# A change to a kernel

A Trainium2 kernel in Tile. Each change is traced through the code before it is run; then its result is given, and at the end why.

## The inputs

From the reference program:

~~~python
D_MODEL = 1024
BATCH = 1
SEQ = 256
DEPTH = 1
N_MIXERS = 2
EPS = 1e-6
ATT_Q_HEADS = 16
ATT_KV_HEADS = 4
ATT_GROUP = ATT_Q_HEADS // ATT_KV_HEADS
ATT_HEAD_DIM = 64
WINDOW = 128
ATT_BLOCK = 128
REL_BUCKETS = 32
REL_MAX_DIST = 128
RET_HEADS = 4
RET_QK_DIM = D_MODEL // RET_HEADS
RET_V_DIM = 2 * RET_QK_DIM
RET_CHUNK = 128
ROPE_BASE = 10000.0
FFN_HIDDEN = -(-8 * D_MODEL // (3 * 256)) * 256
DEPTH_2 = 2
GRID_W = 64
CTX_LEN = 256
LN_EPS = 1e-5
HEAD_DIM = 64
N_HEADS_A = D_MODEL // (2 * HEAD_DIM)
V_DIM = 2 * HEAD_DIM
QK_W = N_HEADS_A * 2 * HEAD_DIM
V_W = N_HEADS_A * V_DIM
ATTN_OUT = V_W
ATTN_SCALE = HEAD_DIM ** -0.5
Q_BLOCK = 128
ROPE_AXIS_PAIRS = HEAD_DIM // 4
CHUNK = 128
SGU_GROUPS = 4
SGU_W = D_MODEL // 2
SGU_GC = SGU_W // SGU_GROUPS
AB_IN = 2 * QK_W + V_W + 2 * SGU_W
AB_OUT = ATTN_OUT + SGU_W
AB_SPLITS = [QK_W, 2 * QK_W, 2 * QK_W + V_W, 2 * QK_W + V_W + SGU_W]
POOL_WINDOWS = (2, 4, 8, 16)
N_POOL_GROUPS = len(POOL_WINDOWS)
P_HEADS = 8
def setup_inputs(seed=0):
    out = dict(first_inputs(seed))
    for name, value in second_inputs(seed + 1).items():
        if name != "x":
            out[name + "_2"] = value
    return out
def setup_inputs(seed=0):
    import zlib
    import numpy as np
    out = dict(_drawn_inputs(seed))
    spreads = {}
    factors = {'att_sink': 64.0,
     'mix_norm_pre': 3.535,
     'mix_norm_post': 2.702,
     'ffn_norm_post': 3.246,
     'ada_b_2': 2.995,
     'diff_lam_2': 5.476,
     'diff_norm_g_2': 23.652,
     'sgu_ln_g_2': 22.225,
     'sgu_ln_b_2': 45.488,
     'sgu_b_2': 7.431,
     'pool_scale_2': 4.878}
    for name, (base, spread) in spreads.items():
        noise = np.random.default_rng([zlib.crc32(name.encode()), seed]).standard_normal(out[name].shape)
        drawn = base * np.exp(spread * noise) if base else spread * noise
        out[name] = __import__('jax').numpy.asarray(drawn.astype(out[name].dtype))
    for name, factor in factors.items():
        out[name] = (out[name] * factor).astype(out[name].dtype)
    return out
~~~

## The kernel

This version passes the check below. Parts that the changes do not touch are left out, as marked.

~~~python
import math
from contextlib import ExitStack
import numpy as np
import concourse.bass as bass
import concourse.tile as tile
from concourse import mybir
from concourse._compat import with_exitstack
F32 = mybir.dt.float32
F32R = mybir.dt.float32r
F16 = mybir.dt.float16
I32 = mybir.dt.int32
U32 = mybir.dt.uint32
AF = mybir.ActivationFunctionType
OP = mybir.AluOpType
AX = mybir.AxisListType.X
P = 128
D = 1024
KD = 8
NTOK = 256
FFT = 22
# ... lines 21 to 24 left out
NEG = -3.0e38
GSC = 16384.0
PAIRS = [(a, 16 // (a + 1)) for a in range(16)]
NCAND = sum(n for _, n in PAIRS)
C_MPRE, C_MPOST, C_FPRE, C_FPOST = 0, 8, 16, 24
C_AB1, C_AB2 = 32, 80
# ... lines 31 to 35 left out
@with_exitstack
def tile_two_blocks(ctx: ExitStack, tc: tile.TileContext, t: dict, taps=None):
    nc = tc.nc
# ... lines 39 to 52 stand in the diff
    p_dr = ctx.enter_context(tc.tile_pool(name="dr", bufs=1, space=bass.MemoryType.DRAM))
    def tap(name, src, view=None):
        if name in taps:
            nc.sync.dma_start(out=taps[name] if view is None else view(taps[name]), in_=src)
    def tap_acc(name, acc):
        if name in taps:
            for i in range(4):
                y = s1(512)
                nc.vector.tensor_copy(out=y, in_=acc[i])
                tap(name, y, lambda a, i=i: a[i // 2 * P:i // 2 * P + P, i % 2 * 512:i % 2 * 512 + 512])
    def mm(shape):
        n = int(np.prod(shape[1:]))
        b = ps_mm.tile([P, 512], F32, tag="mm", name="mm")
        v = b[:, 0:n]
        if len(shape) == 3:
            v = v.rearrange("p (a b) -> p a b", b=shape[2])
        return v
    def acc_tile():
        return [mm([P, 512]) for _ in range(4)]
    def t4(n=1024, dt=F32):
        b = p_t4.tile([P, 1024], F32, tag="t4", name="t4")
        if dt != F32:
            b = b.bitcast(dt)
        return b[:, 0:n]
# ... lines 77 to 81 left out
    def big(dt=F32):
        return p_big.tile([P, 4096], dt, tag="big", name="big")
    def big_T(dt, n=16):
        b = big(dt).rearrange("p (k n) -> p k n", n=NTOK)
# ... lines 86 to 92 stand in the diff
    nc.sync.dma_start(out=c_row, in_=t["c"].partition_broadcast(P))
    nc.sync.dma_start(out=cols, in_=t["cols"])
    nc.sync.dma_start(out=kst, in_=t["kst"])
# ... lines 96 to 111 left out
    def load(src, shape=None):
        r = p_raw.tile([P, 1024], F32, tag="raw", name="raw")
        v = r if shape is None else r.rearrange(shape[0], **shape[1])
        nc.sync.dma_start(out=v, in_=src)
        return r
    def split(r, lo_eng=None):
        hi = p_hi.tile([P, 1024], F32R, tag="hi", name="hi")
        lo = p_lo.tile([P, 1024], F32R, tag="lo", name="lo")
        nc.scalar.activation(out=hi, in_=r, func=AF.Copy)
        (lo_eng or nc.vector).tensor_tensor(out=lo, in0=r, in1=hi.bitcast(F32), op=OP.subtract)
        return hi, lo
    def hilo(src, hi, lo, lo_eng=None):
        nc.scalar.activation(out=hi, in_=src, func=AF.Copy)
        (lo_eng or nc.vector).tensor_tensor(out=lo, in0=src, in1=hi.bitcast(F32), op=OP.subtract)
    def mm3(out, pairs):
        n = len(pairs)
        for i, (sh, sl, mh, ml) in enumerate(pairs):
# ... lines 129 to 131 left out
    def gemm_t(out, wh, wl, hT):
        wh = wh.rearrange("p (k c) -> p k c", c=P)
        wl = wl.rearrange("p (k c) -> p k c", c=P)
        mm3(out, [(wh[:, k, :], wl[:, k, :], hT[0][:, k, :], hT[1][:, k, :]) for k in range(KD)])
    def gemm_n(acc, sT, wh, wl, first, last):
        sh, sl = sT
        for hf in range(2):
            o = acc[hf * 2:hf * 2 + 2]
            w = [slice(c * 512, c * 512 + 512) for c in range(2)]
            tk = slice(hf * P, hf * P + P)
            for c in range(2):
                nc.tensor.matmul(o[c], lhsT=sh[:, tk], rhs=wh[:, w[c]], start=first, stop=False)
            for c in range(2):
                nc.tensor.matmul(o[c], lhsT=sh[:, tk], rhs=wl[:, w[c]], start=False, stop=False)
            for c in range(2):
                nc.tensor.matmul(o[c], lhsT=sl[:, tk], rhs=wh[:, w[c]], start=False, stop=last)
    def silu_row(row):
        nc.scalar.activation(out=row, in_=row, func=AF.Silu)
        return row
    mods = [const.tile([P, 48], F32, name=f"mod{i}") for i in range(4)]
    def ada(w, row, mod, bcol, chunks):
        for j in chunks:
            r = load(w[j])
            nc.vector.scalar_tensor_tensor(out=r, in0=r, scalar=1.0, in1=row, op0=OP.mult, op1=OP.mult,
                                           accum_out=mod[:, j:j + 1])
            if j % 8 == 7:
                s = slice(j - 7, j + 1)
                nc.vector.tensor_tensor(out=mod[:, s], in0=mod[:, s], in1=cols[:, bcol + j - 7:bcol + j + 1],
                                        op=OP.add)
            yield
    pending = []
    def pump(n):
        while n > 0 and pending:
            try:
                next(pending[0])
                n -= 1
            except StopIteration:
                pending.pop(0)
    def drain():
        pump(10 ** 6)
    def row_of(col8):
        out = t4()
        for q in range(2):
            b = mm([P, 4, P])
            for i in range(4):
                nc.tensor.matmul(b[:, i, :], lhsT=col8[:, q * 4 + i:q * 4 + i + 1].to_broadcast([P, P]), rhs=ident,
# ... lines 178 to 185 stand in the diff
        o = p_sm.tile([P, 8], F32, tag="c8", name="c8")
        nc.vector.tensor_tensor(out=o, in0=a, in1=b, op=OP.mult)
        return o
    def fold(sc, sh, g=None, b=None):
        s = p_sm.tile([P, 8], F32, tag="c8", name="c8")
        if g is None:
            nc.vector.tensor_scalar(out=s, in0=sc, scalar1=1.0, scalar2=None, op0=OP.add)
            return s, sh
        nc.vector.scalar_tensor_tensor(out=s, in0=sc, scalar=1.0, in1=g, op0=OP.add, op1=OP.mult)
        if b is None:
            return s, sh
        o = p_sm.tile([P, 8], F32, tag="c8", name="c8")
        nc.vector.scalar_tensor_tensor(out=o, in0=sc, scalar=1.0, in1=b, op0=OP.add, op1=OP.mult)
        nc.vector.tensor_tensor(out=o, in0=o, in1=sh, op=OP.add)
        return s, o
    def to_T(src, sc, sh, dst, tapname=None):
        for q in range(4):
            b = mm([P, 2, NTOK])
            for i in range(2):
                dc = q * 2 + i
                for hf in range(2):
                    nc.tensor.transpose(b[:, i, hf * P:hf * P + P], src[:, hf, dc * P:dc * P + P], ident)
            f = s1(512).rearrange("p (a b) -> p a b", b=NTOK)
            for i in range(2):
                dc = q * 2 + i
                nc.vector.tensor_scalar(out=f[:, i, :], in0=b[:, i, :], scalar1=sc[:, dc:dc + 1],
                                        scalar2=sh[:, dc:dc + 1], op0=OP.mult, op1=OP.add)
            if tapname:
                tap(tapname, f, lambda a, q=q: a[:, q * 2:q * 2 + 2, :])
            s = slice(q * 2, q * 2 + 2)
            hilo(f, dst[0][:, s, :], dst[1][:, s, :])
        return dst
# ... lines 218 to 225 stand in the diff
            nc.scalar.activation(out=s1(512), in_=chunks[i], func=AF.Square, accum_out=ss[:, i:i + 1])
        s4 = ss.rearrange("p (a b) -> p a b", b=2)
        r = sm(2)
        nc.vector.tensor_tensor(out=r, in0=s4[:, :, 0], in1=s4[:, :, 1], op=OP.add)
        rsqrt(r, r, EPS, 1.0 / D)
        return r
    def chunks_of(x):
        return [x[:, i // 2, (i % 2) * 512:(i % 2) * 512 + 512] for i in range(4)]
    def rms_nat(src, dst):
        r = rms_scale(chunks_of(src))
# ... lines 236 to 242 stand in the diff
            tmp = s1(512)
# ... lines 244 to 250 stand in the diff
                tmp = s1(512)
                nc.vector.tensor_tensor(out=tmp, in0=acc[i], in1=grow[:, (i % 2) * 512:(i % 2) * 512 + 512], op=OP.mult)
                nc.vector.scalar_tensor_tensor(out=xc[i], in0=xc[i], scalar=ALPHA, in1=tmp, op0=OP.mult, op1=OP.add)
            mv = ln_stats(X[:, hf, :])
            nc.vector.tensor_scalar(out=n_out[:, hf, :], in0=X[:, hf, :], scalar1=mv[0], scalar2=mv[1],
                                    op0=OP.subtract, op1=OP.mult)
        for hf in range(2):
            tmp = t4()
            nc.gpsimd.tensor_tensor(out=tmp, in0=n_out[:, hf, :], in1=lgrow, op=OP.mult)
            nc.gpsimd.tensor_tensor(out=X[:, hf, :], in0=tmp, in1=lbrow, op=OP.add)
    def ln_stats(src):
        n = src.shape[-1]
        k = n // 512
        st = p_sm.tile([P, 2, 6], F32, tag="st", name="st")
        for i in range(k):
            nc.vector.bn_stats(out=st[:, i, :], in_=src[:, i * 512:i * 512 + 512])
# ... lines 267 to 271 left out
    crow = silu_row(c_row)
    mod1 = mods[0]
    for _ in ada(t["ada1"], crow, mod1, C_AB1, range(0, 16)):
        pass
    rb = const.tile([32, 16], F32, name="rb")
    nc.sync.dma_start(out=rb, in_=t["rel_bias"])
    oh = t4(512)
    nc.sync.dma_start(out=oh[0:32, :], in_=t["relhot"][0:32, :])
    msk = t4(512)
    nc.sync.dma_start(out=msk[0:16, :], in_=t["relhot"][32:48, :])
    b = mm([P, 512])
    nc.tensor.matmul(b[0:16, :], lhsT=rb, rhs=oh[0:32, :], start=True, stop=True)
    nc.vector.tensor_tensor(out=msk[0:16, :], in0=b[0:16, :], in1=msk[0:16, :], op=OP.add)
    btab = p_dr.tile([16, 512], F32, name="btab")
    nc.sync.dma_start(out=btab, in_=msk[0:16, :])
    biases = [big()[:, 0:8 * 384].rearrange("p (h k) -> p h k", k=384) for _ in range(2)]
    bt = btab[:, :]
    for i in range(2):
        nc.sync.dma_start(out=biases[i], in_=bass.AP(tensor=bt.tensor, offset=bt.offset + 8 * i * 512,
# ... lines 291 to 300 stand in the diff
    kT = B2[:, 2048:2560].rearrange("p (j n) -> p j n", n=NTOK)
    vR = B2[:, 2560:3072].rearrange("p (s c) -> p s c", c=NTOK)
    kv = B2[:, 3072:4096].rearrange("p (s c) -> p s c", c=512)
    acc = [mm([P, 512]) for _ in range(2)]
    for k2 in range(4):
        wh, wl = split(load(t["att_kv"][k2]))
        for kk in range(2):
            k = k2 * 2 + kk
            w = slice(kk * 512, kk * 512 + 512)
            for hf in range(2):
                o = acc[hf]
                tk = slice(hf * P, hf * P + P)
                nc.tensor.matmul(o, lhsT=hT[0][:, k, tk], rhs=wh[:, w], start=(k == 0), stop=False)
                nc.tensor.matmul(o, lhsT=hT[0][:, k, tk], rhs=wl[:, w], start=False, stop=False)
                nc.tensor.matmul(o, lhsT=hT[1][:, k, tk], rhs=wh[:, w], start=False, stop=(k == 7))
    for hf in range(2):
        nc.scalar.activation(out=kv[:, hf, :], in_=acc[hf], func=AF.Copy)
    b = mm([P, 2, NTOK])
    for j in range(2):
        for hf in range(2):
            nc.tensor.matmul(b[:, j, (1 - hf) * P:(2 - hf) * P], lhsT=kv[:, hf, j * P:j * P + P], rhs=rev,
                             start=True, stop=True)
    nc.scalar.activation(out=kT, in_=b, func=AF.Copy)
    b = mm([P, 2, NTOK])
# ... lines 325 to 331 stand in the diff
        nc.scalar.activation(out=qT[:, j, :], in_=b, func=AF.Copy, scale=0.125)
    oTh, oTl = big_T(F32R, 8)
    pT_all = big()
    pT_buf = [pT_all[:, 512 * i:512 * i + 512].rearrange("p (s q) -> p s q", q=NTOK) for i in range(8)]
    st = {}
    def a_scores(u):
# ... lines 338 to 340 left out
        pr = slice(64 * par, 64 * par + 64)
        sk = sink[:, head:head + 1]
        b = mm([P, 2, NTOK])
        for hf in range(2):
            nc.tensor.matmul(b[:, hf, :], lhsT=qT[pr, j, hf * P:hf * P + P], rhs=kT[pr, kt, :], start=True, stop=True)
        lg = s1(512).rearrange("p (s q) -> p s q", q=NTOK)
        for hf in range(2):
# ... lines 348 to 354 left out
        for hf in range(2):
# ... lines 356 to 361 left out
        for hf in range(2):
# ... lines 363 to 365 left out
    def a_transpose(u):
        lg = st.pop(("p", u))
        b = mm([P, 2, NTOK])
# ... lines 369 to 372 left out
        nc.scalar.activation(out=pT, in_=b, func=AF.Copy)
        st["t", u] = pT
    def a_values(u):
        j, par = divmod(u, 2)
        pT = st.pop(("t", u))
        if par == 0:
            st["o", j] = mm([P, NTOK])
        o = st["o", j]
        kvh = 2 * (j // 4) + par
        for s in range(2):
            nc.tensor.matmul(o[64 * par:64 * par + 64, :], lhsT=vR[:, s, kvh * 64:kvh * 64 + 64], rhs=pT[:, s, :],
# ... lines 384 to 392 stand in the diff
            a_values(u - 3)
        pump(1)
    acc = acc_tile()
    for k in range(8):
        wh, wl = split(load(t["att_o"][k]))
        gemm_n(acc, (oTh[:, k, :], oTl[:, k, :]), wh, wl, k == 0, k == 7)
# ... lines 399 to 410 stand in the diff
    c2_row = CB[:, 2048:3072]
    cc_row = CB[:, 3072:4096]
    nc.sync.dma_start(out=c2_row, in_=t["c_2"].partition_broadcast(P))
    crow2 = silu_row(c2_row)
    nc.sync.dma_start(out=cc_row, in_=t["c_ctx"].partition_broadcast(P))
    ccrow = silu_row(cc_row)
    mod2, mod3, modc = mods[1], mods[2], mods[3]
    pending.append(ada(t["ada2"][0], crow2, mod2, C_AB2, range(0, 16)))
    pending.append(ada(t["ada2"][0], ccrow, modc, C_AB2, range(0, 16)))
    pending.append(ada(t["ada2"][0], crow2, mod2, C_AB2, range(16, 48)))
    uh, ul = big_T(F32R)[0], big_T(F32R)[0]
    uh2, ul2 = big_T(F32R, 8)
    uT = [(uh[:, j, :], ul[:, j, :]) if j < 16 else (uh2[:, j - 16, :], ul2[:, j - 16, :]) for j in range(FFT)]
    for j in range(FFT):
        b = mm([P, 2, NTOK])
        for s in range(2):
            wh, wl = split(load(t["ffn_in"][s * FFT + j]))
            gemm_t(b[:, s, :], wh, wl, hT)
        a = s1()
        nc.scalar.activation(out=a, in_=b[:, 0, :], func=AF.Silu)
# ... lines 431 to 447 stand in the diff
    to_T(cx, sc, sh, cT)
    sc, sh = fold(mod2[:, 8:16], mod2[:, 0:8])
    hT = to_T(X, sc, sh, hT_tiles(), "ab_hx")
    lamv = t4(256)
# ... lines 452 to 461 left out
    QB = big()
    qT = QB[:, 0:2048].rearrange("p (h n) -> p h n", n=NTOK)
    gv = QB[:, 2048:3072].rearrange("p (s c) -> p s c", c=512)
# ... lines 465 to 479 stand in the diff
        nc.vector.tensor_tensor(out=tb[:, 1], in0=a, in1=sn, op=OP.mult)
        nc.vector.tensor_tensor(out=r3[:, :, 0, :], in0=a, in1=cs, op=OP.mult)
# ... lines 482 to 485 left out
    def nat_T(r, dst):
        bt = mm([P, 4, P])
# ... lines 488 to 502 stand in the diff
                w = slice(kk * 512, kk * 512 + 512)
                for (s, hf, o) in srcs:
                    tk = slice(hf * P, hf * P + P)
# ... lines 506 to 511 stand in the diff
                rope_T(o4[hf], hf, qT[:, q4:q4 + 4, hf * P:hf * P + P])
        elif gidx < 4:
# ... lines 514 to 520 stand in the diff
            for i in range(4):
                nc.scalar.activation(out=vA[:, (i + 2) % 4, gidx % 2 * 512:gidx % 2 * 512 + 512], in_=o4[i],
                                     func=AF.Copy)
# ... lines 524 to 536 stand in the diff
                                op1=OP.mult)
        nc.gpsimd.tensor_tensor(out=gv[:, hf, :], in0=gv[:, hf, :], in1=lg_row[:, 0:512], op=OP.mult)
        nc.gpsimd.tensor_tensor(out=gv[:, hf, :], in0=gv[:, hf, :], in1=lg_row[:, 512:1024], op=OP.add)
        b = mm([P, 4, P])
        for g in range(4):
            nc.tensor.matmul(b[:, g, :], lhsT=sws[:, g, :], rhs=gv[:, hf, g * P:g * P + P], start=True, stop=True)
        for g in range(4):
            nc.vector.scalar_tensor_tensor(out=gu[:, hf, g * P:g * P + P], in0=b[:, g, :],
                                           scalar=cols[:, C_SGUB + g:C_SGUB + g + 1],
                                           in1=gu[:, hf, g * P:g * P + P], op0=OP.add, op1=OP.mult)
    for g2 in range(2):
        b = mm([P, 2, NTOK])
        for i in range(2):
# ... lines 550 to 557 stand in the diff
        h, hf = divmod(u, 2)
        dn = sm(2)
        e2 = t4()
        e = [e2[:, 0:512], e2[:, 512:1024]]
        for m in range(2):
            b = mm([P, 512])
            pr = slice(64 * m, 64 * m + 64)
# ... lines 565 to 575 left out
    def d_transpose(u):
        p = st.pop(("p", u))
        bt = mm([P, 4, P])
        for s in range(4):
            nc.tensor.transpose(bt[:, s, :], p[:, s * P:s * P + P], ident)
        aT = rp[u % 4].rearrange("p (s q) -> p s q", q=P)
        nc.scalar.activation(out=aT, in_=bt, func=AF.Copy)
        st["t", u] = aT
    def d_values(u):
        h, hf = divmod(u, 2)
        aT = st.pop(("t", u))
        if hf == 0:
            st["o", h] = mm([P, 2, P])
# ... lines 589 to 604 left out
    def d_out(h):
        on = st.pop(("n", h))
        b = mm([P, NTOK])
        for z in range(2):
# ... lines 609 to 653 stand in the diff
            g = e2 // 8
            b = mm([P, 2, NTOK])
            for i in range(2):
                wh, wl = split(load(t["u"][li, e2 * 2 + i]), lo_eng)
# ... lines 658 to 677 stand in the diff
            ti4 = tif.rearrange("p (h z) k -> p h z k", z=2)
            nc.vector.tensor_scalar(out=ti4[:, :, 0, :], in0=ti4[:, :, 0, :], scalar1=float(P), scalar2=None,
# ... lines 680 to 683 left out
            for a in range(9):
                for (dst, src, eng) in ((cs, tv4, nc.vector), (ci, ti4, nc.gpsimd)):
                    if a < 8:
                        n = PAIRS[a][1]
                        eng.tensor_tensor(out=dst[:, :, off:off + n], in0=src[:, :, 1, 0:n],
                                          in1=src[:, :, 0, a:a + 1].to_broadcast([P, 16, n]), op=OP.add)
                    else:
                        n = 8
                        eng.tensor_tensor(out=dst[:, :, off:off + n], in0=src[:, :, 0, 8:16],
# ... lines 693 to 700 stand in the diff
                nc.vector.max_index(out=bp[:, h, 0:8], in_max=bs[:, h, 0:8], in_values=s)
                nc.vector.match_replace(out=s, in_to_replace=bs[:, h, 0:8], in_values=s, imm_value=NEG)
                nc.vector.max(out=bs[:, h, 8:16], in_=s)
                nc.vector.max_index(out=bp[:, h, 8:16], in_max=bs[:, h, 8:16], in_values=s)
                if h % 2 == 1:
                    yield
            bpf = qh_flat[:, 2560:2816].rearrange("p (h k) -> p h k", k=16)
            nc.vector.tensor_copy(out=bpf, in_=bp)
            idx = qh_flat[:, 2816:3072].rearrange("p (h k) -> p h k", k=16)
            for h in range(16):
# ... lines 711 to 716 left out
                if h % 2 == 1:
                    yield
            ii = bp.rearrange("p h k -> p (h k)")
            iu = ti.rearrange("p r k -> p (r k)")
# ... lines 721 to 726 left out
            nc.vector.tensor_tensor(out=gt, in0=bs, in1=bs[:, :, 0:1].to_broadcast([P, 16, 16]), op=OP.subtract)
# ... lines 728 to 733 left out
            yield
# ... lines 735 to 752 left out
        def g_block(c, n0):
            sl = slice(n0, n0 + 8)
            def v(q):
                return pk16[:, q, sl].rearrange("p (a n) -> p a n", n=4).unsqueeze(2)
            o = t4(2048, F16)
            o2 = o[:, 0:1024].rearrange("p (a i n) -> p a i n", a=2, n=4)
            o1 = o[:, 1024:1536].rearrange("p (a i n) -> p a i n", a=2, n=4)
            oh_ = o[:, 1536:2048].rearrange("p (a i n) -> p a i n", a=2, n=4)
            nc.vector.tensor_tensor(out=o2, in0=v(1).to_broadcast([P, 2, P, 4]),
                                    in1=iota4.unsqueeze(1).to_broadcast([P, 2, P, 4]), op=OP.is_equal)
            nc.vector.tensor_tensor(out=o1, in0=v(0).to_broadcast([P, 2, 64, 4]),
                                    in1=iota4[:, c * 64:c * 64 + 64, :].unsqueeze(1).to_broadcast([P, 2, 64, 4]),
                                    op=OP.is_equal)
            nc.vector.tensor_tensor(out=oh_, in0=o1, in1=v(2).to_broadcast([P, 2, 64, 4]), op=OP.mult)
            nc.vector.tensor_tensor(out=o1, in0=o1, in1=v(3).to_broadcast([P, 2, 64, 4]), op=OP.mult)
            ol_ = o1
            b = mm([P, 8, 64])
            for n in range(8):
                a, m = divmod(n, 4)
                nc.tensor.matmul(b[:, n, :], lhsT=o2[:, a, :, m], rhs=oh_[:, a, :, m], start=True, stop=False)
                nc.tensor.matmul(b[:, n, :], lhsT=o2[:, a, :, m], rhs=ol_[:, a, :, m], start=False, stop=True)
            for gg in range(4):
                ag = grp(c * 4 + gg)[:, :, sl]
                nc.vector.scalar_tensor_tensor(out=ag, in0=b[:, :, gg * 16:gg * 16 + 16].rearrange("p n i -> p i n"),
                                               scalar=1.0 / GSC, in1=ag, op0=OP.mult, op1=OP.mult)
        acc = None
        def v_pair(e2):
            g = e2 // 8
            o = (e2 % 8) * 2
            w = grp(g)[:, o:o + 2, :]
            wh = s1(512, F32R).rearrange("p (a n) -> p a n", n=NTOK)
            wl = s1(512, F32R).rearrange("p (a n) -> p a n", n=NTOK)
            hilo(w, wh, wl)
# ... lines 786 to 838 stand in the diff
    z = PB[:, 2048:4096].rearrange("p (s d) -> p s d", s=2)
    mTh, mTl = big_T(F32R, 8)
    gTh, gTl = big_T(F32R, 8)
    acc = acc_tile()
    for k in range(8):
        wh, wl = split(load(t["pool_in"][k]))
        gemm_n(acc, (hT[0][:, k, :], hT[1][:, k, :]), wh, wl, k == 0, k == 7)
    for zc, ac in zip(chunks_of(z), acc):
        nc.scalar.activation(out=zc, in_=ac, func=AF.Copy)
    for k in range(8):
        b = mm([P, NTOK])
# ... lines 850 to 852 left out
        hilo(b, mTh[:, k, :], mTl[:, k, :])
    for q in range(2):
        wh, wl = split(load(t["pool_grp"][q]))
        wh = wh.rearrange("p (g k e) -> p g k e", k=2, e=NTOK)
        wl = wl.rearrange("p (g k e) -> p g k e", k=2, e=NTOK)
        for gg in range(2):
            g = q * 2 + gg
            for et in range(2):
                b = mm([P, NTOK])
                es = slice(et * P, et * P + P)
                mm3(b, [(wh[:, gg, k, es], wl[:, gg, k, es], mTh[:, g * 2 + k, :], mTl[:, g * 2 + k, :])
# ... lines 864 to 868 left out
                hilo(f, gTh[:, j, :], gTl[:, j, :])
    acc = acc_tile()
    for k in range(8):
# ... lines 872 to 878 stand in the diff
    n = np.abs(rel)
    nf = np.maximum(n, 1).astype(np.float32)
# ... lines 881 to 883 left out
def _shape_constants():
# ... lines 885 to 888 left out
    row = np.repeat(np.arange(4, dtype=f), 64)
    col = np.tile(np.arange(64, dtype=f), 4)
    inv = (10000.0 ** (-np.arange(16, dtype=f) / f(16))).astype(f)
    ang = np.concatenate([row[:, None] * inv, col[:, None] * inv], axis=-1).astype(f)
# ... lines 893 to 907 left out
    band = band.reshape(4, 2, P, NTOK).transpose(2, 1, 0, 3)
    iota = np.tile(np.repeat(np.arange(P), 4).astype(f), (P, 1))
    return {"iota": iota, "kst": kst, "relhot": relhot, "band": band}
def _layout(i):
    def tT(w, n):
        return w.reshape(KD, P, n, P).transpose(2, 1, 0, 3).reshape(n, P, 1024)
    def colv(v):
        return v.reshape(-1, P).T
    out = dict(_shape_constants())
    out["x"] = i["x"][0]
    out["c"], out["c_2"], out["c_ctx"] = i["c"], i["c_2"], i["c_ctx_2"][None]
    out["ctx"] = i["ctx_2"][0]
# ... lines 920 to 924 left out
    out["ada1"] = i["ada_w"][0].T.reshape(48, P, D)
    out["ada2"] = i["ada_w_2"].transpose(0, 2, 1).reshape(2, 48, P, D)
    order = [(2 * kt + par) * 4 + g for kt in range(2) for g in range(4) for par in range(2)]
    wqkv = i["att_w_qkv"][0]
    out["att_q"] = tT(wqkv[:, :1024].reshape(D, 16, 64)[:, order].reshape(D, 1024), 8)
    out["att_kv"] = wqkv[:, 1024:].reshape(4, 2, P, 512).transpose(0, 2, 1, 3).reshape(4, P, 1024)
    out["att_o"] = i["att_w_o"][0].reshape(16, 64, D)[order].reshape(8, P, D)
    out["ffn_in"] = tT(i["ffn_w_in"][0], 2 * FFT)
    out["ffn_out"] = i["ffn_w_out"][0].reshape(FFT, P, D)
    out["ab_in"] = i["ab_w_in_2"][0].reshape(4, 2, P, 8, 512).transpose(3, 0, 2, 1, 4).reshape(8, 4, P, 1024)
    out["ab_out"] = i["ab_w_out_2"][0].reshape(12, P, D)
    out["diff_lam"] = i["diff_lam_2"].reshape(1, 256)
    out["sgu_ln"] = np.concatenate([i["sgu_ln_g_2"], i["sgu_ln_b_2"]], axis=1)
    out["sgu_w"] = i["sgu_w_2"][0].transpose(2, 0, 1)
    out["ln_g"] = i["ln_g_2"].reshape(4, D)
    out["ln_b"] = i["ln_b_2"].reshape(4, D)
    out["pool_in"] = i["pool_w_in_2"][0].reshape(8, P, D)
# ... lines 942 to 948 stand in the diff
def kernel(**inputs):
    import concourse.bacc as bacc
    from concourse.bass_utils import run_bass_kernel_spmd
# ... lines 952 to 956 left out
    t["out"] = nc.dram_tensor("out_0_dram", (NTOK, D), F32, kind="ExternalOutput").ap()
# ... lines 958 to 960 left out
    return r.results[0]["out_0_dram"].reshape(1, NTOK, D)
~~~

## The check

Each version is built for the chip and then run in the instruction-level simulator with its race detector on. The run must end, and the outputs must be finite and agree with the reference within bounds. A version can fail by a data race, a semaphore race, a deadlock, NaN or inf, wrong values, a read of memory that it has not written, or a refusal by the build. The simulator fills memory that was never written with NaN and refuses most reads of bytes that still belong to an earlier tile. Tile gives a tile its slot at its first write; tiles of one tag take their slots in the order in which the code first writes them, while other ready work may be reordered; a deadlock over slots is found when the kernel is built. The race detector takes semaphore waits and drains, with what follows from them, as order. Queue order serves between TensorE's matmuls and transposes, except in the row-tile case below; on another engine it does not order a compute instruction's write after an earlier compute instruction's read, whatever the distance. It also counts as data races, when nothing orders them, two engines on one PSUM bank and 32-partition quadrant, reads included; two matmuls from different row tiles of one tiling mode into one bank and quadrant; and two Pool instructions in which different Q7 cores both read or both write the same 16 partitions, the cores being counted from each operand's start partition. A wait on an engine's compute instruction covers its earlier compute instructions. Most reads of SBUF or PSUM bytes last written under another tensor's name are refused, padding included.

## Change 1, to the kernel above

~~~diff
--- before.py
+++ after.py
@@ -39,14 +39,12 @@
     ctx.enter_context(nc.allow_non_contiguous_dma(reason="bias table and small rows"))
     taps = taps or {}
     const = ctx.enter_context(tc.tile_pool(name="const", bufs=1))
-    p_x = ctx.enter_context(tc.tile_pool(name="px", bufs=1))
-    p_nat = ctx.enter_context(tc.tile_pool(name="nat", bufs=1))
     p_t4 = ctx.enter_context(tc.tile_pool(name="t4", bufs=5))
     p_raw = ctx.enter_context(tc.tile_pool(name="raw", bufs=4))
     p_hi = ctx.enter_context(tc.tile_pool(name="hi", bufs=3))
     p_lo = ctx.enter_context(tc.tile_pool(name="lo", bufs=3))
     p_h = ctx.enter_context(tc.tile_pool(name="hT", bufs=1))
-    p_big = ctx.enter_context(tc.tile_pool(name="big", bufs=6))
+    p_big = ctx.enter_context(tc.tile_pool(name="big", bufs=7))
     p_s1 = ctx.enter_context(tc.tile_pool(name="s1", bufs=5))
     p_sm = ctx.enter_context(tc.tile_pool(name="sm", bufs=16))
     ps_mm = ctx.enter_context(tc.tile_pool(name="mm", bufs=8, space=bass.MemoryType.PSUM))
@@ -86,7 +84,9 @@
         return [b[:, i * n:(i + 1) * n, :] for i in range(16 // n)]
     cols = const.tile([P, NCOLS], F32, name="cols")
     kst = const.tile([P, NK], F32, name="kst")
-    X = p_x.tile([P, 2, D], F32, name="X")
+    xn = big().rearrange("p (z s d) -> p z s d", z=2, s=2)
+    X, N = xn[:, 0], xn[:, 1]
+    xspill = p_dr.tile([NTOK, D], F32, name="xspill")
     nc.sync.dma_start(out=X[:, 0, :], in_=t["x"][0:P, :])
     nc.sync.dma_start(out=X[:, 1, :], in_=t["x"][P:2 * P, :])
     c_row = t4()
@@ -178,8 +178,10 @@
                                  start=True, stop=True)
             nc.scalar.activation(out=out[:, q * 512:q * 512 + 512], in_=b.rearrange("p a b -> p (a b)"), func=AF.Copy)
         return out
-    def row_dma(src):
+    def row_dma(src, after=None):
         r = t4()
+        if after is not None:
+            nc.vector.tensor_copy(out=r[:, 0:1], in_=after)
         nc.sync.dma_start(out=r, in_=src.partition_broadcast(P))
         return r
     def cmul(a, b):
@@ -218,8 +220,6 @@
     def hT_tiles():
         return (p_h.tile([P, KD, NTOK], F32R, tag="hTh", name="hTh"),
                 p_h.tile([P, KD, NTOK], F32R, tag="hTl", name="hTl"))
-    def nat():
-        return p_nat.tile([P, 2, D], F32, tag="nat", name="nat")
     def rms_scale(chunks):
         ss = sm(4)
         for i in range(4):
@@ -236,7 +236,7 @@
         for hf in range(2):
             nc.vector.tensor_scalar(out=dst[:, hf, :], in0=src[:, hf, :], scalar1=r[:, hf:hf + 1], scalar2=None,
                                     op0=OP.mult)
-    def rms_residual(acc, row):
+    def rms_residual(acc, row, X):
         r = rms_scale(acc)
         xc = chunks_of(X)
         for i in range(4):
@@ -244,7 +244,7 @@
             nc.vector.scalar_tensor_tensor(out=tmp, in0=acc[i], scalar=r[:, i // 2:i // 2 + 1],
                                            in1=row[:, (i % 2) * 512:(i % 2) * 512 + 512], op0=OP.mult, op1=OP.mult)
             nc.vector.tensor_tensor(out=xc[i], in0=xc[i], in1=tmp, op=OP.add)
-    def layer_norm_residual(acc, grow, lgrow, lbrow, n_out):
+    def layer_norm_residual(acc, grow, lgrow, lbrow, X, n_out):
         xc = chunks_of(X)
         for hf in range(2):
             for i in (hf * 2, hf * 2 + 1):
@@ -291,10 +291,9 @@
                                                      ap=[[1, P], [512, 8], [1, 384]]))
     sink = const.tile([P, 16], F32, name="sink")
     nc.sync.dma_start(out=sink, in_=t["sink"].partition_broadcast(P))
-    n1 = nat()
-    rms_nat(X, n1)
+    rms_nat(X, N)
     s1c, b1c = fold(mod1[:, 8:16], mod1[:, 0:8], cols[:, C_MPRE:C_MPRE + 8])
-    hT = to_T(n1, s1c, b1c, hT_tiles(), "h1")
+    hT = to_T(N, s1c, b1c, hT_tiles(), "h1")
     pending.append(ada(t["ada1"], crow, mod1, C_AB1, range(16, 48)))
     B2 = big()
     qT = B2[:, 0:2048].rearrange("p (j n) -> p j n", n=NTOK)
@@ -325,7 +324,7 @@
     for hf in range(2):
         nc.tensor.matmul(b[:, 1 - hf, :], lhsT=rev, rhs=kv[:, hf, 256:512], start=True, stop=True)
     nc.scalar.activation(out=vR, in_=b, func=AF.Copy)
-    for j in range(8):
+    def q_tile(j):
         wh, wl = split(load(t["att_q"][j]))
         b = mm([P, NTOK])
         gemm_t(b, wh, wl, hT)
@@ -384,9 +383,12 @@
                              start=(s == 0), stop=(s == 1))
         if par == 1:
             hilo(st.pop(("o", j)), oTh[:, j, :], oTl[:, j, :])
+    q_tile(0)
     for u in range(16 + 3):
         if u < 16:
             a_scores(u)
+        if u % 2 == 0 and u // 2 + 1 < 8:
+            q_tile(u // 2 + 1)
         if 0 <= u - 2 < 16:
             a_transpose(u - 2)
         if 0 <= u - 3 < 16:
@@ -399,12 +401,11 @@
         pump(1)
     drain()
     prow = row_of(cmul(mod1[:, 16:24], cols[:, C_MPOST:C_MPOST + 8]))
-    rms_residual(acc, prow)
+    rms_residual(acc, prow, X)
     tap("x1a", X, lambda a: a.rearrange("(s p) d -> p s d", p=P))
-    n1 = nat()
-    rms_nat(X, n1)
+    rms_nat(X, N)
     s2c, b2c = fold(mod1[:, 32:40], mod1[:, 24:32], cols[:, C_FPRE:C_FPRE + 8])
-    hT = to_T(n1, s2c, b2c, hT_tiles())
+    hT = to_T(N, s2c, b2c, hT_tiles())
     cT = big_T(F32R, 8)
     CB = big()
     rp = [CB[:, 512 * i:512 + 512 * i] for i in range(4)]
@@ -431,17 +432,16 @@
         u = s1()
         nc.vector.tensor_tensor(out=u, in0=a, in1=b[:, 1, :], op=OP.mult)
         hilo(u, uT[j][0], uT[j][1])
-        pump(2)
+        pump(1)
     acc = acc_tile()
     for k in range(FFT):
         wh, wl = split(load(t["ffn_out"][k]))
         gemm_n(acc, uT[k], wh, wl, k == 0, k == FFT - 1)
         pump(1)
-    drain()
     prow = row_of(cmul(mod1[:, 40:48], cols[:, C_FPOST:C_FPOST + 8]))
-    rms_residual(acc, prow)
+    rms_residual(acc, prow, X)
     tap("block1", X, lambda a: a.rearrange("(s p) d -> p s d", p=P))
-    cx = nat()
+    cx = N
     for hf in range(2):
         nc.sync.dma_start(out=cx[:, hf, :], in_=t["ctx"][hf * P:hf * P + P, :])
     sc, sh = fold(modc[:, 8:16], modc[:, 0:8])
@@ -465,15 +465,12 @@
     gu = QB[:, 3072:4096].rearrange("p (s c) -> p s c", c=512)
     kT = big().rearrange("p (h n) -> p h n", n=512)
     vA = big().rearrange("p (s c) -> p s c", c=D)
-    rpi = 0
     def rope_T(o, hf, dst):
-        nonlocal rpi
         x3 = o.rearrange("p (g z f) -> p g z f", z=2, f=32)
         a, bb = x3[:, :, 0, :], x3[:, :, 1, :]
         cs = cosT[:, hf, 0:32].unsqueeze(1).to_broadcast([P, 8, 32])
         sn = sinT[:, hf, 0:32].unsqueeze(1).to_broadcast([P, 8, 32])
-        r = rp[rpi % 2]
-        rpi += 1
+        r = t4(512)
         r3 = r.rearrange("p (g z f) -> p g z f", z=2, f=32)
         tb = s1(512).rearrange("p (z g f) -> p z g f", z=2, f=32)
         nc.vector.tensor_tensor(out=tb[:, 0], in0=bb, in1=sn, op=OP.mult)
@@ -488,15 +485,19 @@
         for i in range(4):
             nc.tensor.transpose(bt[:, i, :], r[:, i * P:i * P + P], ident)
         nc.scalar.activation(out=dst, in_=bt, func=AF.Copy)
-    pending.append(ada(t["ada2"][1], crow2, mod3, C_AB2 + 48, range(0, 48)))
-    for gidx in range(8):
+    pending.append(ada(t["ada2"][1], crow2, mod3, C_AB2 + 48, range(0, 16)))
+    def crow_next(late):
+        row = row_dma(t["c_2"], late)
+        silu_row(row)
+        yield from ada(t["ada2"][1], row, mod3, C_AB2 + 48, range(16, 48))
+    def ab_group(gidx):
         kvg = 2 <= gidx < 6
         o4 = [mm([P, 512]) for _ in range(4 if kvg else 2)]
         srcs = [(hT, 0, o4[0]), (hT, 1, o4[1])]
         if kvg:
             srcs += [(cT, 0, o4[2]), (cT, 1, o4[3])]
         for k2 in range(4):
-            pump(2)
+            pump(1)
             wh, wl = split(load(t["ab_in"][gidx, k2]))
             for kk in range(2):
                 k = k2 * 2 + kk
@@ -506,6 +507,8 @@
                     nc.tensor.matmul(o, lhsT=s[0][:, k, tk], rhs=wh[:, w], start=(k == 0), stop=False)
                     nc.tensor.matmul(o, lhsT=s[0][:, k, tk], rhs=wl[:, w], start=False, stop=False)
                     nc.tensor.matmul(o, lhsT=s[1][:, k, tk], rhs=wh[:, w], start=False, stop=(k == 7))
+            if k2 < 3:
+                yield
         q4 = gidx % 2 * 4
         if gidx < 2:
             for hf in range(2):
@@ -514,7 +517,7 @@
             for hf in range(2):
                 rope_T(o4[hf], hf, kT[:, q4:q4 + 4, 256 + hf * P:256 + hf * P + P])
             for hf in range(2):
-                r = rp[2 + hf]
+                r = t4(512)
                 nc.scalar.activation(out=r, in_=o4[2 + hf], func=AF.Copy)
                 nat_T(r, kT[:, q4:q4 + 4, hf * P:hf * P + P])
         elif gidx < 6:
@@ -524,13 +527,19 @@
         else:
             for hf in range(2):
                 nc.scalar.activation(out=(gu if gidx == 6 else gv)[:, hf, :], in_=o4[hf], func=AF.Gelu_apprx_tanh)
-    drain()
-    catBl = big_T(F32R)[0]
-    catBh = big_T(F32R)[0]
+        yield
     sws = t4(512).rearrange("p (g c) -> p g c", c=P)
     nc.sync.dma_start(out=sws, in_=t["sgu_w"])
     lg_row = t4(1024)
     nc.sync.dma_start(out=lg_row, in_=t["sgu_ln"].partition_broadcast(P))
+    c1 = big_T(F32R)[0]
+    cat = {}
+    for i in range(4):
+        cat[i] = (c1[:, i, :], c1[:, 8 + i, :])
+        cat[8 + i] = (c1[:, 4 + i, :], c1[:, 12 + i, :])
+    for gidx in (6, 7, 0):
+        for _ in ab_group(gidx):
+            pass
     for hf in range(2):
         mu, rs = ln_stats(gv[:, hf, :])
         nc.vector.tensor_scalar(out=gv[:, hf, :], in0=gv[:, hf, :], scalar1=mu, scalar2=rs, op0=OP.subtract,
@@ -550,8 +559,11 @@
             g = g2 * 2 + i
             for hf in range(2):
                 nc.tensor.transpose(b[:, i, hf * P:hf * P + P], gu[:, hf, g * P:g * P + P], ident)
-        s = slice(8 + g2 * 2, 10 + g2 * 2)
-        hilo(b, catBh[:, s, :], catBl[:, s, :])
+        s = slice(4 + g2 * 2, 6 + g2 * 2)
+        hilo(b, c1[:, s, :], c1[:, 8 + s.start:8 + s.stop, :])
+    for gidx in (2, 4):
+        for _ in ab_group(gidx):
+            pass
     dng = p_sm.tile([P, 1], F32, tag="dng", name="dng", bufs=1)
     nc.vector.tensor_scalar(out=dng, in0=cols[:, C_DNG:C_DNG + 1], scalar1=1.0 - LAM_INIT, scalar2=None, op0=OP.mult)
     def d_scores(u):
@@ -609,45 +621,46 @@
             nc.tensor.transpose(b[:, z * P:z * P + P], on[:, z * P:z * P + P], ident)
         f = s1()
         nc.vector.tensor_scalar(out=f, in0=b, scalar1=dng, scalar2=None, op0=OP.mult)
-        hilo(f, catBh[:, h, :], catBl[:, h, :])
+        hilo(f, cat[h][0], cat[h][1])
+    rest = (x for gidx in (1, 3, 5) for x in ab_group(gidx))
     for u in range(16 + 6):
+        if u == 7:
+            for _ in rest:
+                pass
+            c2 = big_T(F32R)[0]
+            for i in range(4):
+                cat[4 + i] = (c2[:, i, :], c2[:, 4 + i, :])
         if u < 16:
             d_scores(u)
+        for _ in range(2):
+            next(rest, None)
         if 0 <= u - 2 < 16:
             d_transpose(u - 2)
         if 0 <= u - 3 < 16:
             d_values(u - 3)
         if u >= 5 and u % 2 == 1 and (u - 5) // 2 < 8:
             d_out((u - 5) // 2)
+    drain()
     acc = acc_tile()
     for k in range(12):
         wh, wl = split(load(t["ab_out"][k]))
-        gemm_n(acc, (catBh[:, k, :], catBl[:, k, :]), wh, wl, k == 0, k == 11)
+        gemm_n(acc, cat[k], wh, wl, k == 0, k == 11)
     tap_acc("ab_y", acc)
-    def ln_rows(i, j):
-        return row_dma(t["ln_g"][2 * i + j:2 * i + j + 1, :]), row_dma(t["ln_b"][2 * i + j:2 * i + j + 1, :])
-    def peer(li, hT):
+    def ln_rows(i, j, after):
+        k = 2 * i + j
+        return [row_dma(t[n][k:k + 1, :], after) for n in ("ln_g", "ln_b")]
+    def peer(li, hT, ada_next):
         A = {}
-        for g in range(4):
-            A[g] = big()
         qh = big().rearrange("p (g n) -> p g n", n=NTOK)
         scr = big()
         sc_ = scr.rearrange("p (s g k) -> p s g k", g=16, k=P)
-        keys = nat().rearrange("p s (g k) -> p (s g) k", k=P)
-        nc.sync.dma_start(out=keys, in_=t["keys"][li])
-        for j in range(16):
-            wh, wl = split(load(t["wq"][li, j]))
-            b = mm([P, NTOK])
-            gemm_t(b, wh, wl, hT)
-            nc.scalar.activation(out=qh[:, j, :], in_=b, func=AF.Copy)
-        for hf in range(2):
-            for g4 in range(4):
-                b = mm([P, 4, P])
-                for i in range(4):
-                    g = g4 * 4 + i
-                    nc.tensor.matmul(b[:, i, :], lhsT=qh[:, g, hf * P:hf * P + P], rhs=keys[:, g, :],
-                                     start=True, stop=True)
-                nc.scalar.activation(out=sc_[:, hf, g4 * 4:g4 * 4 + 4, :], in_=b, func=AF.Copy)
+        for g in range(4):
+            A[g] = big()
+        keys = []
+        for i in range(2):
+            kt_ = t4()
+            nc.sync.dma_start(out=kt_, in_=t["keys"][li][:, i * 1024:i * 1024 + 1024])
+            keys.append(kt_.rearrange("p (g k) -> p g k", k=P))
         def grp(g):
             return A[g].rearrange("p (i n) -> p i n", n=NTOK)
         def a_pair(e2, lo_eng=None):
@@ -658,20 +671,30 @@
                 gemm_t(b[:, i, :], wh, wl, hT)
             o = (e2 % 8) * 2
             nc.scalar.activation(out=grp(g)[:, o:o + 2, :], in_=b, func=AF.Gelu_apprx_tanh)
-        tops = nat().rearrange("p s d -> p (s d)")
-        tv = tops[:, 0:512].rearrange("p (r k) -> p r k", k=16)
-        ti = tops[:, 512:1024].bitcast(U32).rearrange("p (r k) -> p r k", k=16)
+        top_t = t4()
+        tv = top_t[:, 0:512].rearrange("p (r k) -> p r k", k=16)
+        ti = top_t[:, 512:1024].bitcast(U32).rearrange("p (r k) -> p r k", k=16)
+        tops = t4()
+        def q_group(g):
+            wh, wl = split(load(t["wq"][li, g]))
+            b = mm([P, NTOK])
+            gemm_t(b, wh, wl, hT)
+            nc.scalar.activation(out=qh[:, g, :], in_=b, func=AF.Copy)
+        def s_group(g):
+            b = mm([P, 2, P])
+            for hf in range(2):
+                nc.tensor.matmul(b[:, hf, :], lhsT=qh[:, g, hf * P:hf * P + P], rhs=keys[g // 8][:, g % 8, :],
+                                 start=True, stop=True)
+            nc.scalar.activation(out=sc_[:, :, g, :], in_=b, func=AF.Copy)
+            for hf in range(2):
+                s = sc_[:, hf, g, :]
+                r = hf * 16 + g
+                nc.vector.max(out=tv[:, r, 0:8], in_=s)
+                nc.vector.max_index(out=ti[:, r, 0:8], in_max=tv[:, r, 0:8], in_values=s)
+                nc.vector.match_replace(out=s, in_to_replace=tv[:, r, 0:8], in_values=s, imm_value=NEG)
+                nc.vector.max(out=tv[:, r, 8:16], in_=s)
+                nc.vector.max_index(out=ti[:, r, 8:16], in_max=tv[:, r, 8:16], in_values=s)
         def topk_steps():
-            for hf in range(2):
-                for g in range(16):
-                    s = sc_[:, hf, g, :]
-                    r = hf * 16 + g
-                    nc.vector.max(out=tv[:, r, 0:8], in_=s)
-                    nc.vector.max_index(out=ti[:, r, 0:8], in_max=tv[:, r, 0:8], in_values=s)
-                    nc.vector.match_replace(out=s, in_to_replace=tv[:, r, 0:8], in_values=s, imm_value=NEG)
-                    nc.vector.max(out=tv[:, r, 8:16], in_=s)
-                    nc.vector.max_index(out=ti[:, r, 8:16], in_max=tv[:, r, 8:16], in_values=s)
-                    yield
             tif = qh_flat[:, 0:512].rearrange("p (r k) -> p r k", k=16)
             nc.vector.tensor_copy(out=tif, in_=ti)
             tv4 = tv.rearrange("p (h z) k -> p h z k", z=2)
@@ -693,8 +716,8 @@
                                           in1=src[:, :, 1, 0:1].to_broadcast([P, 16, n]), op=OP.add)
                 off += n
             yield
-            bs = tops[:, 1024:1280].rearrange("p (h k) -> p h k", k=16)
-            bp = tops[:, 1280:1536].bitcast(U32).rearrange("p (h k) -> p h k", k=16)
+            bs = tops[:, 0:256].rearrange("p (h k) -> p h k", k=16)
+            bp = tops[:, 256:512].bitcast(U32).rearrange("p (h k) -> p h k", k=16)
             for h in range(16):
                 s = cs[:, h, :]
                 nc.vector.max(out=bs[:, h, 0:8], in_=s)
@@ -786,53 +809,71 @@
             for i in range(2):
                 vh, vl = split(load(t["v"][li, e2 * 2 + i]))
                 gemm_n(acc, (wh[:, i, :], wl[:, i, :]), vh, vl, e2 == 0 and i == 0, e2 == 63 and i == 1)
+        for g in range(17):
+            if g < 16:
+                q_group(g)
+            if g > 0:
+                s_group(g - 1)
         steps = topk_steps()
         for e2 in range(32):
-            a_pair(e2, nc.gpsimd if e2 < 18 else None)
-            for _ in range(2):
-                next(steps, None)
+            a_pair(e2)
+            next(steps, None)
         for _ in steps:
             pass
-        A[4], A[5] = big(), big()
-        for i in range(16):
+        for g in range(4, 7):
+            A[g] = big()
+        blocks = [0]
+        def g_run(c, upto):
+            while blocks[0] < upto:
+                g_block(c, blocks[0] * 8)
+                blocks[0] += 1
+        for i in range(24):
             a_pair(32 + i)
-            g_block(0, i * 16)
-            g_block(0, i * 16 + 8)
+            g_run(0, (i + 1) * 32 // 24)
         acc = acc_tile()
-        for q in range(2):
-            for i in range(8):
-                v_pair(q * 8 + i)
-            A[6 + q] = big()
-            for i in range(8):
-                a_pair(48 + q * 8 + i)
-        for i in range(16):
-            v_pair(16 + i)
-            g_block(1, i * 16)
-            g_block(1, i * 16 + 8)
+        for i in range(8):
+            v_pair(i)
+        A[7] = big()
+        for i in range(8):
+            a_pair(56 + i)
+        blocks[0] = 0
+        for i in range(24):
+            v_pair(8 + i)
+            g_run(1, (i + 1) * 32 // 24)
+        if ada_next is not None:
+            pending.append(ada_next(A[5][:, 0:1]))
         for i in range(32):
+            if i == 16:
+                xn = big().rearrange("p (z s d) -> p z s d", z=2, s=2)
+                nc.vector.tensor_copy(out=xn[:, 0, :, 0:1], in_=A[5].rearrange("p (a b) -> p a b", a=2)[:, :, 0:1])
+                nc.sync.dma_start(out=xn[:, 0], in_=xspill.rearrange("(s p) d -> p s d", p=P))
             v_pair(32 + i)
-        return acc
+            pump(1)
+        drain()
+        return acc, xn
     p_pk = ctx.enter_context(tc.tile_pool(name="pk", bufs=1))
-    def layer_tail(li, acc, mod):
-        g, b = ln_rows(li, 0)
+    def layer_tail(li, acc, mod, xn, late, ada_next=None):
+        X, n = xn[:, 0], xn[:, 1]
+        g, b = ln_rows(li, 0, late)
         grow = row_of(mod[:, 16:24])
-        n = nat()
-        layer_norm_residual(acc, grow, g, b, n)
+        layer_norm_residual(acc, grow, g, b, X, n)
         o = li * 16
         sc, sh = fold(mod[:, 32:40], mod[:, 24:32], cols[:, C_LNG + o:C_LNG + o + 8], cols[:, C_LNB + o:C_LNB + o + 8])
         hT = to_T(n, sc, sh, hT_tiles(), f"peer_h{li}")
-        acc = peer(li, hT)
+        nc.sync.dma_start(out=xspill.rearrange("(s p) d -> p s d", p=P), in_=X)
+        acc, xn = peer(li, hT, ada_next)
         tap_acc(f"peer_f{li}", acc)
-        g, b = ln_rows(li, 1)
+        X, n = xn[:, 0], xn[:, 1]
+        g, b = ln_rows(li, 1, xn[:, 0, 0, 0:1])
         grow = row_of(mod[:, 40:48])
-        n = nat()
-        layer_norm_residual(acc, grow, g, b, n)
-        return n
-    n = layer_tail(0, acc, mod2)
+        layer_norm_residual(acc, grow, g, b, X, n)
+        return xn
+    xn = layer_tail(0, acc, mod2, xn, gu[:, 1, 0:1], crow_next)
+    X, N = xn[:, 0], xn[:, 1]
     o = C_LNG + 8
     ob_ = C_LNB + 8
     sc, sh = fold(mod3[:, 8:16], mod3[:, 0:8], cols[:, o:o + 8], cols[:, ob_:ob_ + 8])
-    hT = to_T(n, sc, sh, hT_tiles(), "pl_h")
+    hT = to_T(N, sc, sh, hT_tiles(), "pl_h")
     PB = big()
     band = PB[:, 0:2048].rearrange("p (s g n) -> p s g n", g=4, n=NTOK)
     nc.sync.dma_start(out=band, in_=t["band"])
@@ -872,7 +913,7 @@
         wh, wl = split(load(t["pool_out"][k]))
         gemm_n(acc, (gTh[:, k, :], gTl[:, k, :]), wh, wl, k == 0, k == 7)
     tap_acc("pl_y", acc)
-    layer_tail(1, acc, mod3)
+    X = layer_tail(1, acc, mod3, xn, z[:, 1, 0:1])[:, 0]
     for hf in range(2):
         nc.sync.dma_start(out=t["out"][hf * P:hf * P + P, :], in_=X[:, hf, :])
 def _t5_bucket(rel):
@@ -942,7 +983,7 @@
     out["pool_grp"] = i["pool_w_grp_2"][0].reshape(2, 2, 2, P, 256).transpose(0, 3, 1, 2, 4).reshape(2, P, 1024)
     out["pool_out"] = i["pool_w_out_2"][0].reshape(8, P, D)
     out["wq"] = np.stack([tT(w, 16) for w in i["peer_wq_2"]])
-    out["keys"] = i["peer_keys_2"].reshape(2, 16, P, P).transpose(0, 3, 1, 2)
+    out["keys"] = i["peer_keys_2"].reshape(2, 16, P, P).transpose(0, 3, 1, 2).reshape(2, P, 2048)
     out["u"] = i["peer_u_2"].reshape(2, P, P, KD, P).transpose(0, 1, 4, 3, 2).reshape(2, P, P, 1024)
     out["v"] = i["peer_v_2"].reshape(2, P, P, D)
     return {k: np.ascontiguousarray(v) for k, v in out.items()}
~~~

### Trace

1. Hunks in order.
   - Pools: `px` and `nat` go; `big` grows from 6 to 7 slots.
   - `X` becomes `xn[:, 0]` and `N` becomes `xn[:, 1]` of one `big` tile. A DRAM tile `xspill` is added.
   - `row_dma` gains `after`, a DVE copy into `r[:, 0:1]`. `rms_residual` and `layer_norm_residual` take `X`.
   - Query projections become `q_tile(j)` inside the attention loop.
   - FFN: `pump(2)` becomes `pump(1)`, and the `drain()` after ffn_out goes.
   - Rope and ctx copies take `t4(512)` instead of `rp`. `ab_group` is a generator; groups run 6, 7, 0, then 2, 4, then 1, 3, 5 beside the d loop.
   - `catBh/catBl` become `c1`, `c2` through `cat`.
   - `peer`: keys in two `t4`, `top_t` and `tops` in `t4`, `q_group`/`s_group`, A[4..7] reordered, `xn` reloaded from `xspill`. The mod3 chunks 16..47 move into `crow_next`.
   - Tail plumbing, and the host `keys` layout.

2. Space. Removed per partition: 2·1024·4 = 8192 B for `X` and 8192 B for `nat`. Added: 4096·4 = 16384 B. The sum is unchanged.

3. Do `big` slots (7) suffice through attention? Live: xn, two biases, B2, the oTh/oTl tile, pT_all = 6. In the FFN: xn, CB, uh, ul, the uh2/ul2 tile, and cT, first written by `to_T(cx...)` = 6. Each extra tile has a slot.

4. `big` in the second block. The uT tiles end with ffn_out. First writes follow as QB (group 6), c1 (sgu `hilo`), kT (group 2), vA (group 4). With xn, CB and cT that is exactly 7. `c2` is first written by `d_out(4)` at u = 13. cT is read only by groups 2..5, and the `for _ in rest: pass` at u = 7 is the latest point for those. So xn, CB, QB, kT, vA, c1, c2 = 7, with every release earlier in code than the write that needs it.

5. Attention order. `q_tile(0)` precedes the loop; u = 0 makes j = 1, u = 6 makes j = 4, u = 12 makes j = 7. `a_scores` reads `qT[pr, j, ...]` with two u per j (`divmod(u, 2)` in `a_values`), so j = 1 is read at u = 2 and j = 7 at u = 14. The closure reads `hT` at call time, and `hT` is rebound only after the loop. Each write precedes its read.

6. Does the removed drain leave `modc` or `mod2` unfinished? Queue: 16 chunks mod2, 16 modc, 32 mod2. The FFN gives 22 + 22 = 44 steps; `StopIteration` does not lower n. Step 32 finishes `modc`, including the bias add placed before `yield`. `fold(modc...)` and `fold(mod2[:, 8:16]...)` come after step 44. That leaves 20 chunks of mod2, plus 16 of mod3. Eight groups of four `pump(1)` give 32, so 4 remain for the `drain()` before `acc_tile()`. `layer_tail(0)` reads mod2 16..47 after it. Closed.

7. Groups 1, 3, 5. Each has three yields and a last one, 12 in total; two per u finish them at u = 5 (tails at u = 1, 3, 5). The first read of heads 4..7 in qT and kT is `d_scores(8)`; vA columns 512.. are first read later still. Heads 0..3 come from groups 0, 2, 4, run before the loop. The sgu part reads gu, gv from 6 and 7.

8. PSUM, 8 banks of tag `mm`. A suspended kvg group holds 4, `st["o", h]` holds 1, and a score, transpose or output tile comes and goes. That stays at or below 7, and a group finishes its four before the next takes any.

9. `t4`, 5 slots, with the new rope tiles. During group 0: sws, lg_row, r. In the d loop at u = 3, if `p` lies in e2 (lines 565-575 are left out), e2 of 3, 2 and 1 are live, and one `r` makes 4; `nat_T` reads `r` before the next is needed. If `p` is an `s1` tile, three of those and `tb` make 4 of 5, and `on` does not exist before u = 4. Both fit.

10. `cat` indices. i = 0: cat[0] = c1 planes 0, 8; cat[8] = planes 4, 12. The `hilo` for g2 = 1 writes planes 6..7 and 14..15, matching cat[10], cat[11]. cat[7] = c2 planes 3, 7. All twelve pairs are written before ab_out and no plane is shared.

11. Spill. `xspill` is written after the gpsimd writes of X, then read at i = 16 of the last v loop. Could that read pass the write? The Trainium skill says DMAs are not ordered by queue and need the completion semaphore; `xspill` is a pool tile, so the access history gives that wait, and the second layer's write waits on the first read likewise. Both sides are [128, 2, 1024]. The copied column of `xn` is overwritten by the DMA, a write after write on one tile.

12. `big` in `peer`: qh, scr, A0..A3 = 6, xn having ended with the spill and `to_T`. The passing version had 6 slots and wrote A4 and A5 straight after the steps with A0..A3 live, so qh and scr are free there. A4, A5, A6 now make 7. A7's first write is after `v_pair(0..7)`, which are A0's last reads. At i = 16 only A5 (marker read), A6, A7 and the new xn are live.

13. Gates. `(i + 1) * 32 // 24` runs 1, 2, 4, ..., 32: 32 blocks of 8 tokens = 256. c = 0 needs groups 0..3, complete after e2 = 31; `v_pair(0)` follows block 31. c = 1 touches groups 4..7, complete after `a_pair(63)`; `v_pair(32)` follows the last block. `v_pair(8..31)` reads only groups 1..3. Correct.

14. Keys and top-k. Host keys are (2, 128, 2048), group g at columns 128g; `keys[g // 8][:, g % 8, :]` picks it. `s_group(g - 1)` follows `q_group(g - 1)` by one trip. `sc_[:, :, g, :]` and `b` are both [128, 2, 128]. All searches end before the steps overwrite `qh_flat`. `t4` holds two keys tiles and `top_t`, later `top_t`, `tops` and temporaries. Lines 680-683 and 711-752 are left out; whether they index `tops` past 1024 or hold several `t4` cannot be read here.

15. `crow_next`. Its body starts at the first `pump(1)`, reading `A[5][:, 0:1]`, written and still live. 32 pumps run chunks 16..47; `drain()` ends them before `layer_tail(1)` reads mod3 16 and up. `ln_rows` markers `gu[:, 1, 0:1]`, `xn[:, 0, 0, 0:1]` and `z[:, 1, 0:1]` are [128, 1], written earlier, in SBUF and legal for DVE. In `layer_norm_residual` g, b, grow and two `tmp` make 5 `t4`; the crow row ended at the drain.

16. Weighing. No fault appears in the printed lines. The riskiest new access is `c2` with all seven `big` slots taken; the end of `rest` at u = 5 ends cT first. The residual reload is closed by the tracked `xspill` tile. What remains is the unseen use of `tops` and `t4`. The forecast is that the version passes.

Verdict before the run: it passes the check (chance of passing: 88 in 100).

### Result

The version passed the check.

## Why change 1 passed

A near version deadlocked:

~~~text
DeadlockException: Deadlock detected!
Tile big_8494 (needed by I-10094, InstActivation from kernel.py::672) is waiting for a slot of tag 'big' (without tag= or offset=, a tile's tag is its name) of pool 'big' (bufs=7); all of that tag's slots are held by big_1386, big_5589, big_5590, big_5591, big_5592, big_8492, big_8493.
Tile t4_11834 (needed by I-11835, InstTensorTensor from kernel.py::783) is waiting for a slot of tag 't4' (without tag= or offset=, a tile's tag is its name) of pool 't4' (bufs=5); all of that tag's slots are held by t4_10763, t4_10789, t4_11676, t4_11742, t4_11808.
[cut]
~~~

From that version to this one (the hunks that bear on the fault; 9 others are left out):

~~~diff
--- before.py
+++ after.py
@@ -642,4 +641,5 @@
         if u >= 5 and u % 2 == 1 and (u - 5) // 2 < 8:
             d_out((u - 5) // 2)
+    drain()
     acc = acc_tile()
     for k in range(12):
~~~

The tightest place is the `big` tag in `peer`. After the top-k steps A[0] to A[3] are live, and `for g in range(4, 7): A[g] = big()` takes three more, filling all 7 slots. So `CB` must be gone by then. `CB` holds `c2_row`, which `crow2` names, and every remaining `ada` chunk made with `crow2` reads it.

The pumps leave some over. The FFN's 22 + 22 take 44 of 64 chunks, leaving 20; with mod3's first 16 that is 36, and eight groups of four `pump(1)` take 32. The last 4 are run by the new `drain()` before `acc = acc_tile()`, which ends `CB` before `peer`.

The near version had no `drain()` there. Those 4 chunks came out only at `pump(1)` in the last v loop, behind the first write of A[6], so `CB` waited on code that waited for its slot. The message fits: consecutive big_5589 to big_5592 are likely A[0] to A[3], big_8492 and big_8493 A[4] and A[5], the waiting big_8494 A[6] in `a_pair`'s activation, and the much older big_1386 `CB`. The `t4` line is likely a consequence. The rule, that tiles of a tag get slots in first-write order and a slot cycle is found at build, comes from the check's text; the held slots come from the message.

On a chip. No chip run of this version is shown, and a pass in the simulator leaves that open.

The trace in hindsight. The forecast was right, but its reasons only partly cover the real risk. Step 6 counted the leftovers correctly ("so 4 remain for the `drain()`"), yet used the drain only to show that mod2 was complete. Step 12 is where the outcome turns: "A4, A5, A6 now make 7" is correct, but it never asks when `CB` ends, and `CB` would be an eighth tile. Step 16 then named `c2` as the riskiest access, whereas the near run broke at A[6]. Steps 9 and 14 rested partly on left-out lines; the pass settles that the `t4` slots suffice at build and that the unseen `tops` uses do no harm in the simulator.

To carry over. When deferred generator work reads a view of a large pooled tile and a later phase fills every slot of that tag, count the chunks left over and check that the last one is issued before that phase's first write that needs the slot of that tile.
